# Rescheduling the sparse gathers, gate-tile loads, routing scratch and branch-gate projections of the hybrid block

A Trainium2 kernel in Tile, reviewed for correctness before it was run.

## The reference

~~~python
import math
import jax, jax.numpy as jnp
from jax import lax
import numpy as np
D_MODEL = 2048
BATCH = 1
SEQ = 512
DEPTH = 1
CHUNK = 64
Q_BLOCK = 128
EPS = 1e-6
A_HEADS = 8
A_HEAD_DIM = 64
A_V_DIM = 2 * A_HEAD_DIM
A_WIDTH = A_HEADS * A_V_DIM
QK_COLS = A_HEADS * 2 * A_HEAD_DIM
G_GROUPS = 8
G_CHUNK = 128
G_GROUP_DIM = 128
G_WIDTH = G_GROUPS * G_GROUP_DIM
N_BRANCHES = 2
IN_COLS = 2 * QK_COLS + A_WIDTH + 2 * G_WIDTH + N_BRANCHES * D_MODEL
SPLITS = [QK_COLS, 2 * QK_COLS, 2 * QK_COLS + A_WIDTH, 2 * QK_COLS + A_WIDTH + 2 * G_WIDTH]
P_HEADS = 8
P_NKEYS = 128
P_NEXPERTS = P_NKEYS * P_NKEYS
P_KEY_DIM = 256
P_HALF = P_KEY_DIM // 2
P_TOPK = 16
P_TOKEN_BLOCK = 128
kernel_name = "hybrid_diffattn_gmlp_peer_block"
def rmsnorm(x, g):
    xf = x.astype(jnp.float32)
    y = xf * lax.rsqrt(jnp.mean(xf * xf, axis=-1, keepdims=True) + EPS)
    return (y * g.astype(jnp.float32)).astype(x.dtype)
def alibi_slopes(n_heads):
    return jnp.asarray(2.0 ** (-8.0 * np.arange(1, n_heads + 1) / n_heads), dtype=jnp.float32)
def diff_attention(q, k, v, lam, subln_gain, lam_init):
    S = q.shape[1]
    scale = A_HEAD_DIM ** -0.5
    slopes = alibi_slopes(A_HEADS)
    outs = []
    for qb in range(S // Q_BLOCK):
        q0 = qb * Q_BLOCK
        kv = q0 + Q_BLOCK
        qi = q[:, q0:kv]
        kj = k[:, :kv]
        vj = v[:, :kv]
        s = jnp.einsum('bqhmd,bkhmd->bhmqk', qi, kj).astype(jnp.float32) * scale
        tpos = jnp.arange(q0, kv)
        spos = jnp.arange(kv)
        dist = jnp.abs(tpos[:, None] - spos[None, :]).astype(jnp.float32)
        bias = -slopes[:, None, None, None] * dist
        mask = (spos[None, :] // CHUNK) <= (tpos[:, None] // CHUNK)
        s = jnp.where(mask, s + bias, -jnp.inf)
        p = jax.nn.softmax(s, axis=-1)
        attn = p[:, :, 0] - lam * p[:, :, 1]
        outs.append(jnp.einsum('bhqk,bkhd->bqhd', attn.astype(v.dtype), vj))
    o = jnp.concatenate(outs, axis=1)
    return rmsnorm(o, subln_gain) * (1.0 - lam_init)
def spatial_gating(z, v_gain, w_s, b_s):
    B, S, _ = z.shape
    u, vv = z[..., :G_WIDTH], z[..., G_WIDTH:]
    vv = rmsnorm(vv, v_gain).reshape(B, S // G_CHUNK, G_CHUNK, G_GROUPS, G_GROUP_DIM)
    tri = jnp.tril(jnp.ones((G_CHUNK, G_CHUNK), dtype=bool))
    ws = jnp.where(tri[None], w_s, jnp.zeros_like(w_s))
    sv = jnp.einsum('gts,bnsgc->bntgc', ws, vv) + b_s.T[None, None, :, :, None]
    return u * sv.reshape(B, S, G_WIDTH)
def peer(h, w_q, sub_keys, u_emb, v_emb):
    B, S, D = h.shape
    T = B * S
    ht = h.reshape(T, D)
    q = (ht @ w_q).reshape(T, P_HEADS, 2, P_HALF)
    s = jnp.einsum('thpd,pnd->thpn', q, sub_keys).astype(jnp.float32)
    v1, i1 = lax.top_k(s[:, :, 0], P_TOPK)
    v2, i2 = lax.top_k(s[:, :, 1], P_TOPK)
    cand = (v1[..., :, None] + v2[..., None, :]).reshape(T, P_HEADS, P_TOPK * P_TOPK)
    cidx = (i1[..., :, None] * P_NKEYS + i2[..., None, :]).reshape(T, P_HEADS, P_TOPK * P_TOPK)
    top, pos = lax.top_k(cand, P_TOPK)
    eidx = jnp.take_along_axis(cidx, pos, axis=-1)
    gate = jax.nn.softmax(top, axis=-1)
    nb = T // P_TOKEN_BLOCK
    xs = ht.reshape(nb, P_TOKEN_BLOCK, D)
    ids = eidx.reshape(nb, P_TOKEN_BLOCK, P_HEADS * P_TOPK)
    gs = gate.reshape(nb, P_TOKEN_BLOCK, P_HEADS * P_TOPK)
    def block(args):
        xb, ib, gb = args
        u = u_emb[ib]
        a = jnp.einsum('td,tkd->tk', xb, u).astype(jnp.float32)
        act = jax.nn.gelu(a, approximate=False) * gb
        v = v_emb[ib]
        return jnp.einsum('tk,tkd->td', act.astype(v.dtype), v)
    out = lax.map(block, (xs, ids, gs))
    return out.reshape(B, S, D)
def setup_inputs(seed: int = 0) -> dict:
    key = jax.random.key(seed)
    ks = jax.random.split(key, 20)
    f32 = jnp.float32
    nrm = lambda k, shape, s: jax.random.normal(k, shape, f32) * s
    L = DEPTH
    return {
        "x": nrm(ks[0], (BATCH, SEQ, D_MODEL), 1.0),
        "attn_norm": 1.0 + nrm(ks[1], (L, D_MODEL), 0.02),
        "w_in": nrm(ks[2], (L, D_MODEL, IN_COLS), D_MODEL ** -0.5),
        "diff_lambda": nrm(ks[3], (L, 4, A_HEAD_DIM), 0.1),
        "diff_subln": 1.0 + nrm(ks[4], (L, A_V_DIM), 0.02),
        "gmlp_norm": 1.0 + nrm(ks[5], (L, G_WIDTH), 0.02),
        "gmlp_ws": nrm(ks[6], (L, G_GROUPS, G_CHUNK, G_CHUNK), G_CHUNK ** -0.5),
        "gmlp_bs": 1.0 + nrm(ks[7], (L, G_GROUPS, G_CHUNK), 0.01),
        "w_branch_a": nrm(ks[8], (L, A_WIDTH, D_MODEL), A_WIDTH ** -0.5),
        "w_branch_b": nrm(ks[9], (L, G_WIDTH, D_MODEL), G_WIDTH ** -0.5),
        "w_out": nrm(ks[10], (L, D_MODEL, D_MODEL), D_MODEL ** -0.5),
        "ffn_norm": 1.0 + nrm(ks[11], (L, D_MODEL), 0.02),
        "peer_wq": nrm(ks[12], (L, D_MODEL, P_HEADS * P_KEY_DIM), D_MODEL ** -0.5),
        "peer_subkeys": nrm(ks[13], (L, 2, P_NKEYS, P_HALF), P_HALF ** -0.5),
        "peer_u": nrm(ks[14], (L, P_NEXPERTS, D_MODEL), D_MODEL ** -0.5),
        "peer_v": nrm(ks[15], (L, P_NEXPERTS, D_MODEL), P_HEADS ** -0.5),
        "final_norm": 1.0 + nrm(ks[16], (D_MODEL,), 0.02),
    }
def reference(x, attn_norm, w_in, diff_lambda, diff_subln, gmlp_norm, gmlp_ws, gmlp_bs,
              w_branch_a, w_branch_b, w_out, ffn_norm, peer_wq, peer_subkeys, peer_u, peer_v,
              final_norm):
    B, S, _ = x.shape
    for l in range(DEPTH):
        h = rmsnorm(x, attn_norm[l])
        proj = h @ w_in[l]
        q, k, v, z, gate = jnp.split(proj, SPLITS, axis=-1)
        q = q.reshape(B, S, A_HEADS, 2, A_HEAD_DIM)
        k = k.reshape(B, S, A_HEADS, 2, A_HEAD_DIM)
        v = v.reshape(B, S, A_HEADS, A_V_DIM)
        lam_init = 0.8 - 0.6 * math.exp(-0.3 * l)
        lp = diff_lambda[l].astype(jnp.float32)
        lam = jnp.exp(jnp.sum(lp[0] * lp[1])) - jnp.exp(jnp.sum(lp[2] * lp[3])) + lam_init
        o_a = diff_attention(q, k, v, lam, diff_subln[l], lam_init).reshape(B, S, A_WIDTH)
        o_b = spatial_gating(jax.nn.gelu(z, approximate=False), gmlp_norm[l], gmlp_ws[l], gmlp_bs[l])
        g = jax.nn.sigmoid(gate.astype(jnp.float32)).astype(x.dtype).reshape(B, S, N_BRANCHES, D_MODEL)
        merged = g[:, :, 0] * (o_a @ w_branch_a[l]) + g[:, :, 1] * (o_b @ w_branch_b[l])
        x = x + merged @ w_out[l]
        x = x + peer(rmsnorm(x, ffn_norm[l]), peer_wq[l], peer_subkeys[l], peer_u[l], peer_v[l])
    return rmsnorm(x, final_norm)
_first_inputs = setup_inputs
def setup_inputs(seed=0):
    import zlib
    import numpy as np
    out = dict(_first_inputs(seed))
    spreads = {}
    factors = {'diff_lambda': 5.688,
     'diff_subln': 93.175,
     'gmlp_norm': 163.488,
     'gmlp_bs': 200.0,
     'final_norm': 24.669,
     'ffn_norm': 31.573}
    for name, (base, spread) in spreads.items():
        noise = np.random.default_rng([zlib.crc32(name.encode()), seed]).standard_normal(out[name].shape)
        drawn = base * np.exp(spread * noise) if base else spread * noise
        out[name] = __import__('jax').numpy.asarray(drawn.astype(out[name].dtype))
    for name, factor in factors.items():
        out[name] = (out[name] * factor).astype(out[name].dtype)
    return out
_narrow_inputs = setup_inputs
def setup_inputs(seed=0):
    out = dict(_narrow_inputs(seed))
    wider = {'diff_subln': 3.79, 'gmlp_norm': 3.83, 'gmlp_bs': 4.62, 'final_norm': 3.28}
    for name, times in wider.items():
        mean = out[name].mean()
        out[name] = (mean + times * (out[name] - mean)).astype(out[name].dtype)
    return out
_drawn_inputs = setup_inputs
def setup_inputs(seed=0):
    import zlib
    import numpy as np
    out = dict(_drawn_inputs(seed))
    spreads = {}
    factors = {}
    for name, (base, spread) in spreads.items():
        noise = np.random.default_rng([zlib.crc32(name.encode()), seed]).standard_normal(out[name].shape)
        drawn = base * np.exp(spread * noise) if base else spread * noise
        out[name] = __import__('jax').numpy.asarray(drawn.astype(out[name].dtype))
    for name, factor in factors.items():
        out[name] = (out[name] * factor).astype(out[name].dtype)
    return out
~~~

## The kernel before

This version passed the check below.

Parts that the change does not touch are left out, as marked.

~~~python
import math
from contextlib import ExitStack
import concourse.bass as bass
import concourse.tile as tile
from concourse import mybir
from concourse.masks import make_identity
F32 = mybir.dt.float32
BF16 = mybir.dt.bfloat16
F32R = mybir.dt.float32r
I32 = mybir.dt.int32
U32 = mybir.dt.uint32
AF = mybir.ActivationFunctionType
OP = mybir.AluOpType
AX = mybir.AxisListType
PSUM = bass.MemoryType.PSUM
DRAM = bass.MemoryType.DRAM
P = 128
D = 2048
T = 512
NT = T // P
KT = D // P
EPS = 1e-6
HEADS = 8
GROUPS = 8
TOPK = 16
NEXP = 16384
NE = NEXP // P
LAM_INIT = 0.8 - 0.6 * math.exp(0.0)
NEG = -3.0e38
LB = NT - 1
LN = LB * P
XG = ((P, 64), (P + 64, 32))
XN = sum(n for _, n in XG)
T0 = P + XN
TD = T - T0
SLOTS = HEADS * TOPK
XSETS = [SLOTS * n // P for _, n in XG]
SETS = SLOTS + sum(XSETS)
VG = 8
GSTEP = 4
GBUF = 4
CAND = 80
GCH = 16
NCH = TD // GCH
DIRECT = 1
Q0, K0, Z0, G0 = 0, 8, 16, 24
V_NAT, Z_NAT, O_NAT = 0, 2, 4
EQ, EK, EU, EG, EW = 0, 2, 4, 6, 14
def hybrid_block(ctx, tc, x, attn_norm, attn_col, w_in, diff_lambda, diff_subln, gmlp_norm, gmlp_row, wsT, gmlp_bs,
# ... lines 50 to 53 left out
    const = ctx.enter_context(tc.tile_pool(name="const", bufs=1))
    dram = ctx.enter_context(tc.tile_pool(name="dram", bufs=1, space=DRAM))
    small = ctx.enter_context(tc.tile_pool(name="small", bufs=2))
    ident = const.tile([P, P], F32, name="ident")
    make_identity(nc, ident)
    mhalf = const.tile([P, 1], F32, name="mhalf")
    nc.gpsimd.memset(mhalf, -0.5)
    subln = const.tile([P, 1], F32, name="subln")
    nc.gpsimd.dma_start(subln, diff_subln)
    gcol = const.tile([P, KT], F32, name="gcol")
    nc.gpsimd.dma_start(gcol, attn_col)
    gmn = const.tile([P, GROUPS], F32, name="gmn")
    nc.gpsimd.dma_start(gmn, gmlp_norm)
    iota_i = const.tile([P, P], I32, name="iota_i")
    nc.gpsimd.iota(iota_i, pattern=[[1, P]], base=0, channel_multiplier=0)
    iota_f = const.tile([P, P], F32, name="iota_f")
    nc.vector.tensor_copy(iota_f, iota_i)
    folds = []
    for _, n in XG:
        f = const.tile([P, P], F32, name=f"fold{n}")
# ... lines 74 to 79 left out
    x1_d = dram.tile([T, D], F32, name="x1_d")
    h2x_d = dram.tile([XN, D], F32, name="h2x_d")
    ga_d = dram.tile([NE // 2, P, 2, TD], F32, name="ga_d")
    g_d = dram.tile([NCH, P, NE, GCH], F32, name="g_d")
    def rsqrt(ss, n, scale, name, meanwhile=None):
        v = small.tile([P, n], F32, name=name + "v")
        y = small.tile([P, n], F32, name=name + "y")
        t = small.tile([P, n], F32, name=name + "t")
# ... lines 88 to 101 left out
    wp = ctx.enter_context(tc.tile_pool(name="wp", bufs=3))
    main = ExitStack()
    hp = main.enter_context(tc.tile_pool(name="hp", bufs=1, side="right"))
    pt_pool = main.enter_context(tc.tile_pool(name="pt", bufs=2, space=PSUM))
    pp_pool = main.enter_context(tc.tile_pool(name="pp", bufs=3, space=PSUM))
    def pp_tile(name="pp"):
        return pp_pool.tile([P, T], F32, tag="pp", name=name)
    def pt_tile(name="pt"):
        return pt_pool.tile([P, NT, P], F32, tag="pt", name=name)
# ... lines 111 to 113 left out
    pace = [lambda: newest[0]]
    def fix_pace(of):
        pace[0] = of
    more, loads = [None], [0]
    def load_raw(src, shape):
        i = loads[0]
        loads[0] += 1
        if more[0] is not None and i % 7 in (1, 3, 5):
            raw = more[0].tile(shape, F32, tag="raw", name="raw", bufs=3)
        else:
            raw = wp.tile(shape, F32, tag="raw", name="raw", bufs=4)
        nc.sync.dma_start(raw, src)
        return raw
    def load_split_ap(src, shape):
        raw = load_raw(src, shape)
        hi = wp.tile(shape, F32R, tag="wh", name="wh")
        nc.scalar.copy(hi, raw)
        lo = wp.tile(shape, F32R, tag="wl", name="wl")
# ... lines 132 to 144 left out
    last_mm = [None]
    def project(src, xx, name="pp", cuts=1):
        ps = pp_tile(name)[:, :LN]
        ws = [load_split(src, half) for half in range(2)]
# ... lines 149 to 177 left out
    def transpose4(src, after=None):
        pt = pt_tile()
        n = src.shape[-1] // P
        for j in range(n):
            got = nc.tensor.transpose(pt[:, j, :], src[:, j * P:(j + 1) * P], ident)
            if after is not None:
                tc.add_manual_dep(got.ins, after.ins.name, queued, reason="behind the next projection")
        return pt[:, :n, :]
    def split_pair(pair, at, src):
        hi, lo = (t[at] for t in pair)
        nc.scalar.copy(hi, src)
        split_low(lo, src, hi)
    def operand(pool, nk, n, name, tags=("", "")):
        return tuple(pool.tile([P, nk, n], F32R, name=name + c, **({"tag": t} if t else {}))
                     for c, t in zip("HL", tags))
    def row_scale(scr, src):
        ss = small.tile([P, 1], F32, name="ss")
        nc.scalar.activation(scr, src, AF.Square, accum_out=ss)
        return rsqrt(ss, 1, 1.0 / D, "nr")
    def square_sum(pool, ss, src):
        scr = pool.tile([P, 512], BF16, name="sqs", bufs=1)
        nc.scalar.activation(scr, src, AF.Square, accum_out=ss)
    def norm_columns(hn, src, r, gain, tb, pair):
        for q in range(KT // 4):
            qs = slice(q * 512, (q + 1) * 512)
            nc.vector.scalar_tensor_tensor(hn[:, qs], src[:, qs], r, gain[:, qs],
                                           op0=OP.mult, op1=OP.mult)
            split_pair(pair, (slice(None), slice(4 * q, 4 * q + 4), slice(tb * P, (tb + 1) * P)),
                       transpose4(hn[:, qs]))
    def turned(pair, at, src):
        for q in range(src.shape[-1] // 512):
            split_pair(pair, (slice(None), slice(at + 4 * q, at + 4 * q + 4), slice(None)),
                       transpose4(src[:, 512 * q:512 * q + 512]))
    keep = ctx.enter_context(tc.tile_pool(name="keep", bufs=1, reuse_waits="tile"))
    slot_e = keep.tile([P, SLOTS], I32, name="slot_e")
    slot_g = keep.tile([P, SLOTS], F32, name="slot_g")
    slot_a = keep.tile([P, SLOTS], F32, name="slot_a")
    xslot_e = [keep.tile([P, n], I32, name=f"xslot_e{n}") for n in XSETS]
    xslot_g = [keep.tile([P, n], F32, name=f"xslot_g{n}") for n in XSETS]
    xslot_a = [keep.tile([P, n], F32, name=f"xslot_a{n}") for n in XSETS]
    h2n = keep.tile([P, D], F32, name="h2n")
    acc0 = h2n
    h2x, accx, rows = [], [], {}
    items = [(table, g, s) for groups in ([-1], range(len(XG))) for table in (u_emb, v_emb)
             for g in groups for s in range(SLOTS if g < 0 else XSETS[g])]
    U_END = 2 * SLOTS + sum(XSETS)
    AT_U, AT_V = 240, 240 + 2 * NE
    knots = [(14, 0), (AT_U, 212), (AT_V - 8, U_END), (AT_V, U_END), (AT_V + 222, len(items))]
    taken, eaten = [0], [0]
    def due(at):
        for (t0, n0), (t1, n1) in zip(knots, knots[1:]):
            if at < t1:
                return max(n0, n0 + (at - t0) * (n1 - n0) // (t1 - t0))
        return len(items)
    def column(i, tiles, x):
        _, g, s = items[i]
        return (tiles if g < 0 else x[g])[:, s:s + 1]
    def sparse_step(at, folded=None):
        while eaten[0] < min(taken[0], due(at - GBUF)):
            i = eaten[0]
            table, g, s = items[i]
            row, a = rows.pop(i), column(i, slot_a, xslot_a)
            behind = pace[0]()
            if table is u_emb:
                used = nc.vector.scalar_tensor_tensor(row, row, 1.0, h2n if g < 0 else h2x[g],
                                                      op0=OP.mult, op1=OP.mult, accum_out=a)
            else:
# ... lines 245 to 249 left out
            if at < AT_U:
                tc.add_manual_dep(used.ins, behind.ins.name, queued, reason="behind the splits of its lead")
# ... lines 252 to 257 left out
        while taken[0] < min(due(at), eaten[0] + GBUF, len(items)):
# ... lines 259 to 261 left out
            row = gat.tile([P, D], F32, tag="gat", name="gat")
# ... lines 263 to 265 left out
            tc.add_manual_dep(got.ins, pace[0]().ins.name, paced,
# ... lines 267 to 270 left out
    def lists(pool, tb):
        return (pool.tile([P, 2 * HEADS, TOPK], F32, tag=f"tv{tb % 2}", name=f"tv{tb}"),
                pool.tile([P, 2 * HEADS, TOPK], U32, tag=f"ti{tb % 2}", name=f"ti{tb}"),
                pool.tile([P, HEADS, TOPK], F32, tag=f"cv{tb % 2}", name=f"cv{tb}"),
                pool.tile([P, HEADS, TOPK], U32, tag=f"ci{tb % 2}", name=f"ci{tb}"))
# ... lines 276 to 281 left out
    def top_keys(pool, tb, n, src):
        tv, ti = top[tb][:2]
        scr = pool.tile([P, P], F32, name="tscr", bufs=2)
        top16(tv[:, n, :], ti[:, n, :], src, scr)
    def candidates(pool, tb, h0=0, n=HEADS):
        tv = top[tb][0]
        a, b = tv[:, 2 * h0:2 * (h0 + n):2, :], tv[:, 2 * h0 + 1:2 * (h0 + n):2, :]
        cand = pool.tile([P, n, CAND], F32, name=f"cand{n}")
# ... lines 290 to 296 left out
    def top_pairs(pool, tb, h, cand=None):
# ... lines 298 to 300 left out
        scr = pool.tile([P, CAND], F32, name="cscr")
        top16(cv[:, h, :], ci[:, h, :], cand, scr)
    def places(pool, pos):
        def whole(name, *args, **ops):
            u = pool.tile([P, P], U32, name="ru")
            nc.vector.tensor_scalar(u, pos, *args, **ops)
            f = pool.tile([P, P], F32, name=name)
# ... lines 308 to 311 left out
        down = pool.tile([P, P], F32, name="down")
        nc.vector.scalar_tensor_tensor(down, part, 9.0, col, op0=OP.is_equal, op1=OP.mult)
        nc.vector.tensor_sub(col, col, down)
        row = pool.tile([P, P], F32, name="rf0")
# ... lines 316 to 320 left out
    def route(rtp, gbp, tb):
        if tb > DIRECT:
# ... lines 323 to 329 left out
            for c in range(0, P, n):
                nc.gpsimd.dma_start(h2x[g][c:c + n, :], h2x_d[t0 - P:t0 - P + n, :])
            cands = candidates(rtp, tb)
            yield 1.0
            for h in range(HEADS):
                top_pairs(rtp, tb, h, cands[:, h, :])
                yield 1.0
        tv, ti, cv, ci = top[tb]
        gate = slot_g.rearrange("p (h k) -> p h k", h=HEADS) if tb == 0 else \
            rtp.tile([P, HEADS, TOPK], F32, name="gate")
        nc.vector.tensor_tensor(gate, cv, cv[:, :, 0:1].to_broadcast([P, HEADS, TOPK]),
                                op=OP.subtract)
        yield 1.8
        nc.scalar.activation(gate, gate, AF.Exp)
        yield 1.8
        gs = small.tile([P, HEADS], F32, name="gs")
        nc.vector.tensor_reduce(gs, gate, axis=AX.X, op=OP.add)
        nc.vector.reciprocal(gs, gs)
        nc.vector.tensor_mul(gate, gate, gs.unsqueeze(2).to_broadcast([P, HEADS, TOPK]))
        tif = rtp.tile([P, 2 * HEADS, TOPK], F32, name="tif")
        nc.vector.tensor_copy(tif, ti)
        yield 1.5
        at = places(rtp, ci.rearrange("p a b -> p (a b)"))
        yield 2.0
        cols = []
        for p, rf in enumerate(at):
            sel = rtp.tile([P, HEADS, TOPK], F32, name=f"sel{p}")
            for hh_ in range(0, HEADS, 2):
                hs = slice(hh_, hh_ + 2)
                oh = rtp.tile([P, 2, TOPK, TOPK], F32, name="oh")
                ohf = oh.rearrange("p h k r -> p (h k) r")
                nc.vector.tensor_tensor(
                    ohf, rf[:, hs].rearrange("p h k -> p (h k)").unsqueeze(2).to_broadcast([P, 32, TOPK]),
                    iota_f[:, :TOPK].unsqueeze(1).to_broadcast([P, 32, TOPK]), op=OP.is_equal)
                nc.vector.tensor_tensor(
                    oh, oh, tif[:, 2 * hh_ + p:2 * hh_ + 4:2, :].unsqueeze(2).to_broadcast(
                        [P, 2, TOPK, TOPK]), op=OP.mult)
                nc.vector.tensor_reduce(sel[:, hs].rearrange("p h k -> p (h k)"), ohf, axis=AX.X, op=OP.add)
                yield 1.8
            cols.append(sel.rearrange("p h k -> p (h k)"))
        if tb <= 1:
            ef = rtp.tile([P, SLOTS], F32, name="ef")
# ... lines 372 to 375 left out
        if tb == 1:
            ei = rtp.tile([P, SLOTS], I32, name="ei")
            nc.vector.tensor_copy(ei, ef)
            gf = gate.rearrange("p a b -> p (a b)")
            for g, (t0, n) in enumerate(XG):
                m = XSETS[g]
                for j in range(P // n):
                    to, of = slice(j * n, (j + 1) * n), (slice(t0 - P, t0 - P + n), slice(j * m, (j + 1) * m))
                    nc.scalar.dma_start(xslot_e[g][to, :], ei[of])
                    nc.scalar.dma_start(xslot_g[g][to, :], gf[of])
        yield 1.8
        pt = pt_tile("prt")
        for j, t in enumerate(cols + [gate.rearrange("p a b -> p (a b)")]):
            nc.tensor.transpose(pt[:, j, :], t, ident)
        idx = gbp.tile([P, P], F32, name="idx")
        nc.scalar.copy(idx, pt[:, 0, :])
        away = gbp.tile([P, P], F32, name="away")
        nc.scalar.mul(away, pt[:, 1, :], -1.0)
        share = gbp.tile([P, 2, P], F32, name="share")
# ... lines 395 to 397 left out
        state[tb] = (idx, away, share)
    hh = operand(hp, KT, LN, "h", ("hH", "hL"))
    sparse = ExitStack()
    kv_stack, rt0_stack, early, ps_stack = ExitStack(), ExitStack(), ExitStack(), ExitStack()
    kvp = kv_stack.enter_context(tc.tile_pool(name="kv", bufs=1, side="right"))
    pS_pool = ps_stack.enter_context(tc.tile_pool(name="pS", bufs=1, space=PSUM))
    kE = kvp.tile([P, HEADS, P], F32, name="kE")
    vE = kvp.tile([P, HEADS * P], F32, name="vE")
    dist = kvp.tile([P, T], F32, name="dist")
    nlam = kvp.tile([P, 1], F32, name="nlam")
    def scores_to_attn(pool, h, pS, kv, name="s"):
        slope = 2.0 ** (-(h + 1))
        s = pool.tile([P, 2, kv], F32, tag=name, name=name)
        dsl = dist[:, T - kv:].unsqueeze(1).to_broadcast([P, 2, kv])
        nc.vector.scalar_tensor_tensor(s, dsl, -8.0 * slope, pS[:, :, :kv], op0=OP.mult, op1=OP.add)
        nb = small.tile([P, 2], F32, name="nb")
        nc.vector.tensor_reduce(nb, s, axis=AX.X, op=OP.max)
        nc.vector.tensor_scalar(nb, nb, -0.125, None, op0=OP.mult)
        zs = small.tile([P, 2], F32, name="zs")
# ... lines 417 to 419 left out
        rz = small.tile([P, 2], F32, name="rz")
# ... lines 421 to 426 left out
    def weighted_values(pool, attn, po, values):
        nb = len(values)
        pt = transpose4(attn)
        aT = pool.tile([P, nb, P], F32, tag="aT", name="aT")
# ... lines 431 to 433 left out
    def head_norm(pool, po, pair, at, after=None):
        n = po.shape[1]
        o = pool.tile([P, n, P], F32, name="o")
        nc.scalar.copy(o, po)
        sq = pool.tile([P, n, P], F32, name="sq", bufs=1)
        nc.vector.tensor_mul(sq, o, o)
        ms = small.tile([P, n], F32, name="ms")
# ... lines 441 to 444 left out
        oT = pool.tile([P, n, P], F32, name="oT", bufs=1)
# ... lines 446 to 450 left out
    ea = early.enter_context(tc.tile_pool(name="ea", bufs=1))
    more[0] = early.enter_context(tc.tile_pool(name="more", bufs=1))
    x0 = ea.tile([P, D], F32, name="x0")
# ... lines 454 to 456 left out
    e2p = e2.enter_context(tc.tile_pool(name="e2", bufs=1))
# ... lines 458 to 465 left out
    with tc.tile_pool(name="e1", bufs=1) as e1:
        sqx = e1.tile([P, D], BF16, name="sqx")
        r0 = ea.tile([P, 1], F32, name="r0")
        nc.vector.tensor_copy(r0, row_scale(sqx, x0))
    with tc.tile_pool(name="et", bufs=2, reuse_waits="tile") as et, \
            tc.tile_pool(name="et1", bufs=1, reuse_waits="tile") as et1:
        dist_i = et1.tile([P, T], I32, name="dist_i")
# ... lines 473 to 476 left out
        dl = et1.tile([P, 4, 64], F32, name="dl")
        nc.gpsimd.dma_start(dl.rearrange("p a b -> p (a b)"), bcast_rows(diff_lambda, 256))
        lp = et1.tile([P, 2, 64], F32, name="lp")
        nc.vector.tensor_mul(lp, dl[:, 0::2, :], dl[:, 1::2, :])
        ls = et1.tile([P, 2], F32, name="ls")
        nc.vector.tensor_reduce(ls, lp, axis=AX.X, op=OP.add)
        le = et1.tile([P, 2], F32, name="le")
# ... lines 484 to 486 left out
        gmr = et1.tile([P, GROUPS * P], F32, name="gmr")
        nc.gpsimd.dma_start(gmr, bcast_rows(gmlp_row, GROUPS * P))
        wsE = et1.tile([P, GROUPS, P], F32, name="wsE")
# ... lines 490 to 492 left out
        bsE = et1.tile([P, GROUPS], F32, name="bsE")
        nc.gpsimd.dma_start(bsE, gmlp_bsT)
        qE = et1.tile([P, HEADS, P], F32, name="qE")
        def heads_of(src, dst, c):
            nat = et.tile([P, 512], F32, name="nat")
            nc.scalar.mul(nat, row_product(src, hE, "qk"), r0)
            nc.vector.tensor_copy(dst[:, 4 * c:4 * c + 4, :], transpose4(nat))
        def early_heads(c):
            po = pS_pool.tile([P, NT, P], F32, tag="po", name="po")
            for h in range(4 * c, 4 * c + 4):
                pS = pS_pool.tile([P, 2, T], F32, tag="pS", name="pS")
# ... lines 504 to 514 left out
        vv = et1.tile([P, GROUPS * P], F32, name="vv")
        ssq = et1.tile([P, 2], F32, name="vsq")
# ... lines 517 to 521 left out
        ss = small.tile([P, 1], F32, name="vss")
# ... lines 523 to 525 left out
        for c in range(2):
            ut = et.tile([P, 4, P], F32, name="utE")
# ... lines 528 to 533 left out
            ob = et.tile([P, 4, P], F32, name="obE", bufs=1)
# ... lines 535 to 538 left out
    with tc.tile_pool(name="em", bufs=1, reuse_waits="tile") as em, \
            tc.tile_pool(name="em2", bufs=2, reuse_waits="tile") as em2:
        mE = em.tile([P, D], F32, name="mE")
        gainL = em.tile([P, D], F32, name="gainL")
        nc.gpsimd.dma_start(gainL, bcast_rows(attn_norm, D))
        xts = []
        def fetch(b):
            xts.append(em.tile([P, D], F32, name="xt"))
            nc.gpsimd.dma_start(xts[b], x[(b + 1) * P:(b + 2) * P, :])
        def norm_late(b):
            hn = em.tile([P, D], F32, name="hnL")
# ... lines 550 to 553 left out
        for br in range(2):
            for c in range(4):
                cs = slice(512 * c, 512 * c + 512)
                sg = em2.tile([P, 512], F32, name="sgE")
# ... lines 558 to 567 left out
    rt0 = rt0_stack.enter_context(tc.tile_pool(name="rt0", bufs=1, side="right", reuse_waits="tile"))
    with tc.tile_pool(name="ew", bufs=1, reuse_waits="tile") as ew, \
            tc.tile_pool(name="ew2", bufs=2, reuse_waits="tile") as ew2:
        gain = ew.tile([P, D], F32, name="gainE")
        nc.gpsimd.dma_start(gain, bcast_rows(ffn_norm, D))
        skE = ew.tile([P, 2, P], F32, name="skE")
        nc.gpsimd.dma_start(skE, skT)
        ssq = ew.tile([P, 4], F32, name="xsq")
# ... lines 576 to 580 left out
        ss = small.tile([P, 1], F32, name="x1s")
        nc.vector.tensor_reduce(ss, ssq, axis=AX.X, op=OP.add)
        h2P = e2p.tile([P, KT, P], F32, tag="eH", name="h2P")
# ... lines 584 to 589 left out
        for c in range(4):
            nat = ew2.tile([P, 512], F32, name="natq")
            nc.scalar.copy(nat, row_product(e_nat[EW + c], h2P, "wq"))
            qt = ew2.tile([P, 4, P], F32, name="qtE")
            nc.scalar.copy(qt, transpose4(nat))
            pt = pt_tile("psc")
            for j in range(4):
                mm(pt[:, j, :], qt[:, j, :], skE[:, j % 2, :], start=True, stop=True)
            for j in range(4):
                top_keys(rt0, 0, 4 * c + j, pt[:, j, :])
# ... lines 600 to 607 left out
    gat = ctx.enter_context(tc.tile_pool(name="gat", bufs=GBUF, reuse_waits="tile"))
    late[0] = 0
    branch = ExitStack()
    def branch_tiles(i):
        return operand(branch.enter_context(tc.tile_pool(name=f"abp{i}", bufs=1)), 8, LN, f"ab{i}")
    aa = branch_tiles(0)
    with tc.tile_pool(name="att", bufs=2, reuse_waits="tile") as att, \
            tc.tile_pool(name="att1", bufs=1, reuse_waits="tile") as att1:
        tail = None
        for h in range(HEADS):
            ps = project(w_in[Q0 + h], hh, "qk")
            q = att.tile([P, LN], F32, name="q")
            nc.scalar.copy(q, ps)
            ps = project(w_in[K0 + h], hh, "qk")
            if tail is not None:
                head_norm(att, *tail, last_mm[0])
            k = att.tile([P, LN], F32, name="k")
            nc.scalar.copy(k, ps)
            if h % 4 == 0:
                vN = att1.tile([P, LB, 4 * P], F32, name="vN")
                pS = pS_pool.tile([P, 2, T], F32, tag="pS", name="pv")
                banks = [pp_tile("pv"), pp_tile("pv"), pS[:, 0, :]]
                project_rows(w_nat[V_NAT + h // 4], hh, banks)
                for b in range(LB):
                    nc.scalar.copy(vN[:, b, :], banks[b])
            po = pS_pool.tile([P, NT, P], F32, tag="po", name="po")
            for qb in range(LB):
                kv = (qb + 2) * P
                pS = pS_pool.tile([P, 2, T], F32, tag="pS", name="pS")
                for m in range(2):
                    ms = slice(m * 64, (m + 1) * 64)
                    qs = q[ms, qb * P:(qb + 1) * P]
                    mm(pS[:, m, :P], qs, kE[ms, h, :], start=True, stop=True)
                    mm(pS[:, m, P:kv], qs, k[ms, :kv - P], start=True, stop=True)
                hs = slice(h % 4 * P, h % 4 * P + P)
                weighted_values(att, scores_to_attn(att, h, pS, kv), po[:, qb, :],
                                [vE[:, h * P:(h + 1) * P]] + [vN[:, b, hs] for b in range(qb + 1)])
            tail = (po[:, :LB, :], aa, (slice(None), h))
        head_norm(att, *tail)
    ps_stack.close()
    kv_stack.close()
    mid = ExitStack()
    mgp = mid.enter_context(tc.tile_pool(name="mgp", bufs=1, side="right", reuse_waits="tile"))
    mT = mgp.tile([P, KT, LN], F32, name="mT")
    def merge(br, pair):
        with tc.tile_pool(name="gt", bufs=2, reuse_waits="tile") as gt:
            def unit(n):
                sg = gt.tile([P, LN], F32, name="sg")
                nc.scalar.activation(sg, project(w_in[G0 + KT * br + n], hh, "gate"), AF.Sigmoid)
                return sg
            ahead = [unit(0)]
            for n in range(KT):
                if n + 1 < KT:
                    ahead.append(unit(n + 1))
                sg = ahead[n]
                hi, lo = load_split(w_ab[n], br)
                pb = pp_tile("branch")[:, :LN]
                mm3(pb, hi, lo, *pair, 0, True, True, 0, LN)
                if br == 0:
                    nc.vector.tensor_mul(mT[:, n, :], sg, pb)
                else:
                    nc.vector.tensor_mul(sg, sg, pb)
                    nc.vector.tensor_add(mT[:, n, :], mT[:, n, :], sg)
    merge(0, aa)
    branch.close()
    bb = branch_tiles(1)
    with tc.tile_pool(name="gm", bufs=2, reuse_waits="tile") as gm, \
            tc.tile_pool(name="gm1", bufs=1, reuse_waits="tile") as gm1, \
            tc.tile_pool(name="pn", bufs=3, reuse_waits="tile", space=PSUM) as pn_pool:
        ws = gm1.tile([P, GROUPS, P], F32, name="ws")
        nc.gpsimd.dma_start(ws, wsT)
        nc.gpsimd.affine_select(out=ws, in_=ws, compare_op=OP.is_ge, fill=0.0, base=0,
                                pattern=[[0, GROUPS], [1, P]], channel_multiplier=-1)
        bs = gm1.tile([P, GROUPS, P], F32, name="bs")
        nc.gpsimd.dma_start(bs.rearrange("p a b -> p (a b)"), bcast_rows(gmlp_bs, GROUPS * P))
        vv = gm1.tile([P, LB, GROUPS * P], F32, name="vvL")
        ssq = gm1.tile([P, LB, 2], F32, name="vsqL")
        for c in range(2):
            cs = slice(512 * c, 512 * c + 512)
            banks = [pn_pool.tile([P, T], F32, name="pn") for b in range(LB)]
            project_rows(w_nat[Z_NAT + c], hh, banks)
            for b in range(LB):
                nc.scalar.activation(vv[:, b, cs], banks[b], AF.Gelu)
                square_sum(gm, ssq[:, b, c:c + 1], vv[:, b, cs])
        ss = small.tile([P, LB], F32, name="vssL")
# ... lines 693 to 696 left out
        for g in range(GROUPS):
            ps = project(w_in[Z0 + g], hh, "uu")
            ut = gm.tile([P, LN], F32, name="ut", bufs=1)
            nc.scalar.activation(ut, ps, AF.Gelu)
            pt = pt_tile("psv")
            for b in range(LB):
                mm(pt[:, b, :], vv[:, b, g * P:(g + 1) * P], ws[:, g, :], start=True, stop=True)
            ob = gm.tile([P, LB, P], F32, name="ob", bufs=1)
            nc.vector.scalar_tensor_tensor(
# ... lines 706 to 708 left out
            nc.vector.tensor_mul(obf, obf, ut)
            split_pair(bb, (slice(None), g), obf)
    merge(1, bb)
    branch.close()
    mm_pair = operand(hp, KT, LN, "m", ("hH", "hL"))
    for n in range(KT):
        split_pair(mm_pair, (slice(None), n), mT[:, n, :])
    mid.close()
    with tc.tile_pool(name="res", bufs=1, reuse_waits="tile") as res, \
            tc.tile_pool(name="res2", bufs=2, reuse_waits="tile") as res2, \
            tc.tile_pool(name="pn", bufs=3, reuse_waits="tile", space=PSUM) as pn_pool:
        x1 = res.tile([P, LB, D], F32, name="x1")
        ssq = res.tile([P, LB, 4], F32, name="ssq")
        nc.scalar.dma_start(x1, x[P:, :].rearrange("(b p) d -> p b d", p=P))
        gain = res.tile([P, D], F32, name="gain2")
        nc.gpsimd.dma_start(gain, bcast_rows(ffn_norm, D))
        for c in range(4):
            cs = slice(512 * c, 512 * c + 512)
            banks = [pp_tile("wo") if c % 2 else pn_pool.tile([P, T], F32, name="pn") for b in range(LB)]
            project_rows(w_nat[O_NAT + c], mm_pair, banks)
# ... lines 729 to 731 left out
        ss = small.tile([P, LB], F32, name="x1sL")
# ... lines 733 to 735 left out
        for b in range(LB):
            nc.gpsimd.dma_start(x1_d[(b + 1) * P:(b + 2) * P, :], x1[:, b, :])
            hn = res2.tile([P, D], F32, name="hn2")
# ... lines 739 to 741 left out
    gap = ctx.enter_context(tc.tile_pool(name="gap", bufs=2, reuse_waits="tile"))
    gb_stack, rt = ExitStack(), ExitStack()
    gbp = gb_stack.enter_context(tc.tile_pool(name="gbp", bufs=2, reuse_waits="tile"))
    rtp = rt.enter_context(tc.tile_pool(name="rtp", bufs=1, reuse_waits="tile"))
    pg_pool = main.enter_context(tc.tile_pool(name="pg", bufs=3, reuse_waits="tile", space=PSUM))
    sk = rtp.tile([P, 2, P], F32, name="sk")
    nc.gpsimd.dma_start(sk, skT)
    spp = sparse.enter_context(tc.tile_pool(name="spp", bufs=1, side="right"))
    score = {tb: spp.tile([P, 2 * HEADS, P], F32, name=f"score{tb}") for tb in range(1 + DIRECT, NT)}
# ... lines 751 to 753 left out
    def weights(k):
        while len(raws) < min(k + 7, len(feed)):
            src, shape = feed[len(raws)]
            raws.append(wp.tile(shape, F32, tag="raw", name="raw", bufs=4))
# ... lines 758 to 763 left out
    def split_next():
        src, shape = raws[len(halves)], feed[len(halves)][1]
        hi = wp.tile(shape, F32R, tag="wh", name="wh")
        nc.scalar.copy(hi, src)
        lo = wp.tile(shape, F32R, tag="wl", name="wl")
# ... lines 769 to 771 left out
    for n in range(2 * HEADS):
        ps = project(w_q[n], hh, "wq", 2 if n == 0 else 1)
        qt = rtp.tile([P, LN], F32, name="qt", bufs=2)
# ... lines 775 to 787 left out
    def gate_ones(td):
        idx, away, share = state[(T0 + td) // P]
        at = (T0 + td) % P
        hot = gbp.tile([P, GSTEP, P], F32, name="hot", bufs=3)
# ... lines 792 to 795 left out
    def gate_scale(g):
        g["og"] = gbp.tile([P, GSTEP, P], F32, name="og")
        for j in range(GSTEP):
            at = slice(g["at"] + j, g["at"] + j + 1)
            off = gbp.tile([P, P], F32, name="off", bufs=4)
# ... lines 801 to 803 left out
    def gate_matmul(g):
        g["pg"] = pg_pool.tile([P, GSTEP, P], F32, name="pgt")
        for j in range(GSTEP):
            mm(g["pg"][:, j, :], g["hot"][:, j, :], g["og"][:, j, :], start=True, stop=True)
    def gate_out(g):
        at = g["td"] % GCH
        if at == 0:
            built.append(gbp.tile([P, NE, GCH], F32, tag="gs", name="gs", bufs=2))
# ... lines 812 to 837 left out
    def routes():
        for tb in range(1, NT):
            yield from route(rtp, gbp, tb)
    rgen, ggen = routes(), gates()
    credit = 0.0
    fix_pace(lambda: halves[-1][2])
    ordered = ExitStack()
    ordered.enter_context(tc.manual_schedule())
    def finish(i, ps):
        ga = gap.tile([P, TD], F32, name="ga")
        nc.scalar.activation(ga, ps, AF.Gelu)
        nc.scalar.dma_start(ga_d[i // 2][:, i % 2, :], ga)
    NG = NE // VG
    blocks = [(a, min(TD, a + P - (T0 + a) % P)) for a in [0] + [c for c in range(1, TD) if (T0 + c) % P == 0]]
    nb = len(blocks)
    gas, gms, As, pools = {}, {}, {}, {}
    def load_ga(u):
        if u < 4 * NG:
            gas[u] = pools["vp"].tile([P, 2, TD], F32, name="vga", bufs=4)
            nc.sync.dma_start(gas[u], ga_d[u])
    def load_g(grp):
        if grp < NG:
            gms[grp] = pools["vp"].tile([P, NCH, VG, GCH], F32, name="vg", bufs=2)
            nc.scalar.dma_start(
                gms[grp], g_d[:, :, grp * VG:(grp + 1) * VG, :].rearrange("c p e t -> p c e t"))
    def gated(u):
        if u < 4 * NG:
            for j in range(2):
                av = gas[u][:, j, :].rearrange("p (c t) -> p c t", c=NCH)
                nc.vector.tensor_tensor(av, av, gms[u // 4][:, :, 2 * (u % 4) + j, :], op=OP.mult)
    def split_gated(u):
        if u < 4 * NG:
            grp, e0 = u // 4, 2 * (u % 4)
            pool = pools["accp" if grp % 2 else "vp"]
            for j in range(2):
                aH = pool.tile([P, TD], F32R, tag=f"aH{e0 + j}", name="aH", bufs=1)
                nc.scalar.copy(aH, gas[u][:, j, :])
                aL = pool.tile([P, TD], F32R, tag=f"aL{e0 + j}", name="aL", bufs=1)
                split_low(aL, gas[u][:, j, :], aH)
                As[grp, e0 + j] = aH, aL
    def open_pool(name, side, bufs=1):
        pools[name] = ctx.enter_context(
            tc.tile_pool(name=name, bufs=bufs, side=side, reuse_waits="tile"))
    before = None
    for i in range(NE):
        ps = pp_tile("pa")[:, :TD]
        for half in range(2):
            hi, lo = weights(2 * i + half)
            mm3(ps, hi, lo, *hh, 8 * half, half == 0, half == 1, XN, LN)
            step = 2 * i + half
            if ggen is not None and next(ggen, "end") == "end":
                ggen = None
            sparse_step(AT_U + step)
            if half == 0 and before is not None:
                finish(*before)
            if half == 1 and rgen is not None:
                credit += 0.0 if i < 2 else 1.8
                while credit > 0 and rgen is not None:
                    cost = next(rgen, None)
                    if cost is None:
                        rgen = None
                        rt.close()
                    else:
                        credit -= cost
            if "vp" not in pools and rgen is None and ggen is None:
                gb_stack.close()
                open_pool("vp", "left")
                opened = step
                load_g(0)
            elif "vp" in pools:
                u, odd = divmod(step - opened - 2, 2)
                if 0 <= u < 4 and not odd:
                    load_ga(u)
                if 4 <= u < 8 and not odd:
                    gated(u - 4)
                if 4 <= u < 8 and odd:
                    split_gated(u - 4)
                    load_ga(u)
                if u == 5 and not odd:
                    load_g(1)
        before = i, ps
    finish(*before)
    assert (0, VG - 1) in As and eaten[0] >= U_END, (eaten, U_END)
    sparse.close()
    main.close()
    open_pool("accp", "right")
    accp = pools["accp"]
    with tc.tile_pool(name="pv", bufs=4, space=PSUM, reuse_waits="tile") as pv_pool, \
            tc.tile_pool(name="py", bufs=4, space=PSUM, reuse_waits="tile") as py_pool:
        accT = accp.tile([P, KT, TD], F32, name="accT")
        for g in range(len(XG)):
            accx.append(accp.tile([P, D], F32, name=f"accx{g}"))
        fgain = accp.tile([P, D], F32, name="fgain")
        sums = accp.tile([P, nb, 4], F32, name="sums")
        nc.gpsimd.memset(sums, 0.0)
        for a, g in zip(xslot_a, xslot_g):
            nc.scalar.activation(a, a, AF.Gelu)
            nc.vector.tensor_mul(a, a, g)
        k, before = 2 * NE, None
        last = KT * (NG - 1)
        ys, yps = [], {}
        def settle(step, pv):
            grp, n = divmod(step, KT)
            if grp == 0:
# ... lines 942 to 944 left out
        def turn(n):
            q = n // 4
            if n % 4 == 0:
                for b in range(nb):
                    yps[b] = py_pool.tile([P, 4, P], F32, name="yps")
            for b, (c0, c1) in enumerate(blocks):
                nc.tensor.transpose(yps[b][:c1 - c0, n % 4, :], accT[:, n, c0:c1], ident)
        def gather_out(q):
            cs = slice(512 * q, 512 * q + 512)
            for b, (c0, c1) in enumerate(blocks):
                y = ys[b][:c1 - c0, cs]
                nc.vector.tensor_add(y, y, yps[b][:c1 - c0].rearrange("p a b -> p (a b)"))
                scr = accp.tile([P, 512], BF16, name="sqs", bufs=2)
# ... lines 958 to 963 left out
        def finish_rows(acc, t0, n, before):
            for _ in before():
                yield
            scr = gat.tile([P, D], F32, tag="gat", name="gat")
            ss = small.tile([P, 1], F32, name="ss")
            nc.scalar.activation(scr, acc, AF.Square, accum_out=ss)
            yield
            v = small.tile([P, 1], F32, name="nrv")
            y = small.tile([P, 1], F32, name="nry")
            t = small.tile([P, 1], F32, name="nrt")
# ... lines 974 to 984 left out
        def add_first():
            first = gat.tile([P, D], F32, tag="gat", name="gat")
# ... lines 987 to 991 left out
        def fold_rows(accx, fold):
            yield
            for q in range(4):
                cs = slice(512 * q, 512 * q + 512)
                ps = py_pool.tile([P, 4, P], F32, name="yps").rearrange("p a b -> p (a b)")
                mm(ps, fold, accx[:, cs], start=True, stop=True)
                nc.scalar.copy(accx[:, cs], ps)
                if q % 2:
                    yield
        ends = []
        def folded(g):
            ends.append(finish_rows(accx[g], *XG[g], lambda: fold_rows(accx[g], folds[g])))
        for step in range(KT * NG):
            grp, n = divmod(step, KT)
            u, w = divmod(step, 4)
            hi, lo = weights(k)
            k += 1
            pv = pv_pool.tile([P, TD], F32, name="pvt")
            for j in range(VG):
                aH, aL = As[grp, j]
                mm(pv, hi[:, j, :], aH, start=j == 0, stop=False)
                mm(pv, hi[:, j, :], aL, start=False, stop=False)
                mm(pv, lo[:, j, :], aH, start=False, stop=j == VG - 1)
            if w == 0:
                if n == 0:
                    load_g(grp + 2)
                gated(u + 4)
            elif w == 1:
                split_gated(u + 4)
                load_ga(u + 8)
            if before is not None:
                settle(*before)
                if before[0] >= last:
                    turn(before[0] - last)
                    if before[0] % 4 == 3:
                        gather_out((before[0] - last) // 4)
            before = step, pv
            if step == 1:
                for g, (t0, n) in enumerate(XG):
                    nc.gpsimd.memset(accx[g], 0.0)
                    nc.scalar.dma_start(accx[g][:n, :], x1_d[t0:t0 + n, :])
            if step == 8:
                nc.scalar.dma_start(fgain, bcast_rows(final_norm, D))
            if step == 20:
                ends.append(finish_rows(acc0, 0, P, add_first))
            ends[:] = [e for e in ends if next(e, "end") != "end"]
            sparse_step(AT_V + step, folded)
            if step == last:
                for b, (c0, c1) in enumerate(blocks):
                    ys.append(gat.tile([P, D], F32, tag="gat", name="gat"))
                    nc.scalar.dma_start(ys[b][:c1 - c0, :], x1_d[T0 + c0:T0 + c1, :])
        assert eaten[0] == len(items) and not ends, (eaten, len(items))
        settle(*before)
        turn(KT - 1)
        gather_out(3)
        ss = small.tile([P, nb], F32, name="fs")
        nc.vector.tensor_reduce(ss, sums, axis=AX.X, op=OP.add)
        r = rsqrt(ss, nb, 1.0 / D, "fr", lambda: final_gain(slice(1536, D)))
        for b, (c0, c1) in enumerate(blocks):
            y = ys[b]
# ... lines 1052 to 1061 left out
_ARGS = ["x", "attn_norm", "attn_col", "w_in", "diff_lambda", "diff_subln", "gmlp_norm", "gmlp_row", "wsT",
# ... lines 1063 to 1100 left out
def kernel(**inputs):
# ... lines 1102 to 1105 left out
    for name, a in _layout(inputs).items():
        arrays[f"in_{name}"] = a
        aps.append(nc.dram_tensor(f"in_{name}", a.shape, mybir.dt.from_np(a.dtype),
                                  kind="ExternalInput").ap())
    out = nc.dram_tensor("out_y", (T, D), F32, kind="ExternalOutput").ap()
# ... lines 1111 to 1115 left out
~~~

## The change

The change evens out engine load around the two dense PEER phases. Sixteen of the first block's value gathers move into the second phase, and its row finish moves from step 20 to step 44 to follow them. The gate loads are cut into six parts and, with the small slot copies, move from the ScalarE queue to the GpSimd queue. The one-hot routing scratch becomes bf16 for faster VectorE passes, and the first two gate projections of the merge are issued before the last head's normalisation so TensorE has work there.

~~~diff
--- before.py
+++ after.py
@@ -217,13 +217,16 @@
     xslot_a = [keep.tile([P, n], F32, name=f"xslot_a{n}") for n in XSETS]
     h2n = keep.tile([P, D], F32, name="h2n")
     acc0 = h2n
     h2x, accx, rows = [], [], {}
-    items = [(table, g, s) for groups in ([-1], range(len(XG))) for table in (u_emb, v_emb)
-             for g in groups for s in range(SLOTS if g < 0 else XSETS[g])]
-    U_END = 2 * SLOTS + sum(XSETS)
+    EARLY_V = 112
+    items = [(u_emb, -1, s) for s in range(SLOTS)] + [(v_emb, -1, s) for s in range(EARLY_V)]
+    items += [(u_emb, g, s) for g in range(len(XG)) for s in range(XSETS[g])]
+    U_END = len(items)
+    items += [(v_emb, -1, s) for s in range(EARLY_V, SLOTS)]
+    items += [(v_emb, g, s) for g in range(len(XG)) for s in range(XSETS[g])]
     AT_U, AT_V = 240, 240 + 2 * NE
-    knots = [(14, 0), (AT_U, 212), (AT_V - 8, U_END), (AT_V, U_END), (AT_V + 222, len(items))]
+    knots = [(14, 0), (AT_U, 212), (AT_V - 8, U_END), (AT_V, U_END), (AT_V + 238, len(items))]
     taken, eaten = [0], [0]
     def due(at):
         for (t0, n0), (t1, n1) in zip(knots, knots[1:]):
             if at < t1:
@@ -345,9 +348,9 @@
         gs = small.tile([P, HEADS], F32, name="gs")
         nc.vector.tensor_reduce(gs, gate, axis=AX.X, op=OP.add)
         nc.vector.reciprocal(gs, gs)
         nc.vector.tensor_mul(gate, gate, gs.unsqueeze(2).to_broadcast([P, HEADS, TOPK]))
-        tif = rtp.tile([P, 2 * HEADS, TOPK], F32, name="tif")
+        tif = rtp.tile([P, 2 * HEADS, TOPK], BF16, name="tif")
         nc.vector.tensor_copy(tif, ti)
         yield 1.5
         at = places(rtp, ci.rearrange("p a b -> p (a b)"))
         yield 2.0
@@ -355,9 +358,9 @@
         for p, rf in enumerate(at):
             sel = rtp.tile([P, HEADS, TOPK], F32, name=f"sel{p}")
             for hh_ in range(0, HEADS, 2):
                 hs = slice(hh_, hh_ + 2)
-                oh = rtp.tile([P, 2, TOPK, TOPK], F32, name="oh")
+                oh = rtp.tile([P, 2, TOPK, TOPK], BF16, name="oh")
                 ohf = oh.rearrange("p h k r -> p (h k) r")
                 nc.vector.tensor_tensor(
                     ohf, rf[:, hs].rearrange("p h k -> p (h k)").unsqueeze(2).to_broadcast([P, 32, TOPK]),
                     iota_f[:, :TOPK].unsqueeze(1).to_broadcast([P, 32, TOPK]), op=OP.is_equal)
@@ -380,10 +383,10 @@
             for g, (t0, n) in enumerate(XG):
                 m = XSETS[g]
                 for j in range(P // n):
                     to, of = slice(j * n, (j + 1) * n), (slice(t0 - P, t0 - P + n), slice(j * m, (j + 1) * m))
-                    nc.scalar.dma_start(xslot_e[g][to, :], ei[of])
-                    nc.scalar.dma_start(xslot_g[g][to, :], gf[of])
+                    nc.gpsimd.dma_start(xslot_e[g][to, :], ei[of])
+                    nc.gpsimd.dma_start(xslot_g[g][to, :], gf[of])
         yield 1.8
         pt = pt_tile("prt")
         for j, t in enumerate(cols + [gate.rearrange("p a b -> p (a b)")]):
             nc.tensor.transpose(pt[:, j, :], t, ident)
@@ -610,8 +613,13 @@
     branch = ExitStack()
     def branch_tiles(i):
         return operand(branch.enter_context(tc.tile_pool(name=f"abp{i}", bufs=1)), 8, LN, f"ab{i}")
     aa = branch_tiles(0)
+    gt = branch.enter_context(tc.tile_pool(name="gt", bufs=3, reuse_waits="tile"))
+    def unit(gt, br, n):
+        sg = gt.tile([P, LN], F32, name="sg")
+        nc.scalar.activation(sg, project(w_in[G0 + KT * br + n], hh, "gate"), AF.Sigmoid)
+        return sg
     with tc.tile_pool(name="att", bufs=2, reuse_waits="tile") as att, \
             tc.tile_pool(name="att1", bufs=1, reuse_waits="tile") as att1:
         tail = None
         for h in range(HEADS):
@@ -642,24 +650,20 @@
                 hs = slice(h % 4 * P, h % 4 * P + P)
                 weighted_values(att, scores_to_attn(att, h, pS, kv), po[:, qb, :],
                                 [vE[:, h * P:(h + 1) * P]] + [vN[:, b, hs] for b in range(qb + 1)])
             tail = (po[:, :LB, :], aa, (slice(None), h))
+        ahead = [unit(gt, 0, n) for n in range(2)]
         head_norm(att, *tail)
     ps_stack.close()
     kv_stack.close()
     mid = ExitStack()
     mgp = mid.enter_context(tc.tile_pool(name="mgp", bufs=1, side="right", reuse_waits="tile"))
     mT = mgp.tile([P, KT, LN], F32, name="mT")
-    def merge(br, pair):
-        with tc.tile_pool(name="gt", bufs=2, reuse_waits="tile") as gt:
-            def unit(n):
-                sg = gt.tile([P, LN], F32, name="sg")
-                nc.scalar.activation(sg, project(w_in[G0 + KT * br + n], hh, "gate"), AF.Sigmoid)
-                return sg
-            ahead = [unit(0)]
+    def merge(br, pair, gt, ahead):
+        if True:
             for n in range(KT):
-                if n + 1 < KT:
-                    ahead.append(unit(n + 1))
+                if n + 1 < KT and n + 1 >= len(ahead):
+                    ahead.append(unit(gt, br, n + 1))
                 sg = ahead[n]
                 hi, lo = load_split(w_ab[n], br)
                 pb = pp_tile("branch")[:, :LN]
                 mm3(pb, hi, lo, *pair, 0, True, True, 0, LN)
@@ -667,9 +671,9 @@
                     nc.vector.tensor_mul(mT[:, n, :], sg, pb)
                 else:
                     nc.vector.tensor_mul(sg, sg, pb)
                     nc.vector.tensor_add(mT[:, n, :], mT[:, n, :], sg)
-    merge(0, aa)
+    merge(0, aa, gt, ahead)
     branch.close()
     bb = branch_tiles(1)
     with tc.tile_pool(name="gm", bufs=2, reuse_waits="tile") as gm, \
             tc.tile_pool(name="gm1", bufs=1, reuse_waits="tile") as gm1, \
@@ -707,9 +711,10 @@
                 op0=OP.mult, op1=OP.add)
             obf = ob.rearrange("p a b -> p (a b)")
             nc.vector.tensor_mul(obf, obf, ut)
             split_pair(bb, (slice(None), g), obf)
-    merge(1, bb)
+    gt = branch.enter_context(tc.tile_pool(name="gt", bufs=3, reuse_waits="tile"))
+    merge(1, bb, gt, [unit(gt, 1, 0)])
     branch.close()
     mm_pair = operand(hp, KT, LN, "m", ("hH", "hL"))
     for n in range(KT):
         split_pair(mm_pair, (slice(None), n), mT[:, n, :])
@@ -854,13 +859,16 @@
     def load_ga(u):
         if u < 4 * NG:
             gas[u] = pools["vp"].tile([P, 2, TD], F32, name="vga", bufs=4)
             nc.sync.dma_start(gas[u], ga_d[u])
-    def load_g(grp):
+    GPART = 3
+    def load_g(grp, part):
         if grp < NG:
-            gms[grp] = pools["vp"].tile([P, NCH, VG, GCH], F32, name="vg", bufs=2)
-            nc.scalar.dma_start(
-                gms[grp], g_d[:, :, grp * VG:(grp + 1) * VG, :].rearrange("c p e t -> p c e t"))
+            if part == 0:
+                gms[grp] = pools["vp"].tile([P, NCH, VG, GCH], F32, name="vg", bufs=2)
+            c = slice(part * GPART, part * GPART + GPART)
+            nc.gpsimd.dma_start(
+                gms[grp][:, c], g_d[c, :, grp * VG:(grp + 1) * VG, :].rearrange("c p e t -> p c e t"))
     def gated(u):
         if u < 4 * NG:
             for j in range(2):
                 av = gas[u][:, j, :].rearrange("p (c t) -> p c t", c=NCH)
@@ -902,20 +910,23 @@
             if "vp" not in pools and rgen is None and ggen is None:
                 gb_stack.close()
                 open_pool("vp", "left")
                 opened = step
-                load_g(0)
+                load_g(0, 0)
             elif "vp" in pools:
-                u, odd = divmod(step - opened - 2, 2)
+                part = step - opened
+                if part < NCH // GPART:
+                    load_g(0, part)
+                elif part < 2 * (NCH // GPART):
+                    load_g(1, part - NCH // GPART)
+                u, odd = divmod(step - opened - 8, 2)
                 if 0 <= u < 4 and not odd:
                     load_ga(u)
                 if 4 <= u < 8 and not odd:
                     gated(u - 4)
                 if 4 <= u < 8 and odd:
                     split_gated(u - 4)
                     load_ga(u)
-                if u == 5 and not odd:
-                    load_g(1)
         before = i, ps
     finish(*before)
     assert (0, VG - 1) in As and eaten[0] >= U_END, (eaten, U_END)
     sparse.close()
@@ -1011,11 +1022,11 @@
                 aH, aL = As[grp, j]
                 mm(pv, hi[:, j, :], aH, start=j == 0, stop=False)
                 mm(pv, hi[:, j, :], aL, start=False, stop=False)
                 mm(pv, lo[:, j, :], aH, start=False, stop=j == VG - 1)
+            if n < NCH // GPART:
+                load_g(grp + 2, n)
             if w == 0:
-                if n == 0:
-                    load_g(grp + 2)
                 gated(u + 4)
             elif w == 1:
                 split_gated(u + 4)
                 load_ga(u + 8)
@@ -1031,9 +1042,10 @@
                     nc.gpsimd.memset(accx[g], 0.0)
                     nc.scalar.dma_start(accx[g][:n, :], x1_d[t0:t0 + n, :])
             if step == 8:
                 nc.scalar.dma_start(fgain, bcast_rows(final_norm, D))
-            if step == 20:
+            if step == 44:
+                assert eaten[0] >= U_END + SLOTS - EARLY_V, eaten
                 ends.append(finish_rows(acc0, 0, P, add_first))
             ends[:] = [e for e in ends if next(e, "end") != "end"]
             sparse_step(AT_V + step, folded)
             if step == last:
~~~

## The check

The check is the build for the chip, then a run in the instruction-level simulator with its race detector on. The run must end, and the outputs must be finite and agree with the reference within bounds. The ways it can end:

A. it passes
B. a data race: two accesses to the same memory (SBUF, PSUM or DRAM) that nothing orders, a PSUM bank conflict among them
C. a semaphore race: a wait that different increments can meet, or an increment or clear that is not ordered with a wait and can change what the wait sees
D. deadlock or hang: instructions wait on each other for ever, whether the build finds the cycle, the simulator stops, or the run times out
E. NaN or inf turns up in an output or on the way
F. wrong values: finite, but they differ from the reference by more than the check allows
G. a read of memory that was never written or still holds another tile's data, or an access out of bounds
H. the build refuses the kernel: no space, an operand or instruction that the hardware rules do not allow, or a check of the builder such as low-precision accumulation
I. the chip stops the program with an error

## The review, before the run

**Item order and counts.** `SLOTS`=128 and `XSETS`=[64, 32]. The new list is 128 u, 112 v, 96 extra u (`U_END`=336), 16 v and 96 extra v, 448 in all. Each table and slot still appears once. `acc0 = h2n` is still written only after the 128 u items that read it, and accumulation order per accumulator is unchanged.

At the end of the first phase `due(491)`=336, so `eaten[0] >= U_END` holds. At second-phase step 44, `eaten` is `due(AT_V+39)` = 336 + 39·112//238 = 354. The new assert needs 352, so `add_first` follows every write of `acc0` by a v item.

**Extra slots consumed earlier.** This is the place that deserves the least trust. The first extra u row is gathered at step 58 (was 80) and eaten at step 62 (was 84). By the credit of 1.8 per pair of steps, the `xslot_e` copies are segment 13 of `route(1)`, run at i=13, step 27. That is safe.

`h2x[0]` is loaded in `route(2)`, apparently after 16 `top_keys` segments that begin at i=15. At 1.3 each the load lands at step 53. Only a cost near 2 would be too late. `top_pairs` on 80 columns is charged 1.0, so 1.0 to 1.5 is likely for 128 columns. For `h2x[1]` the margin is far larger (about step 111 against 190).

**`gat` slots (4).** The new rate is 112/238 per step, so at most two rows are outstanding over the four-step lag. Two rows, `first` and `scr` make four.

At step 240, item 446 is eaten before the three `ys` tiles are created. Item 447 holds the fourth slot and is eaten at step 242. The last `finish_rows` takes `scr` around step 246 in that slot. The generator has 13 turns (243 to 255). The visible part uses four yields, and the hidden remainder would need more than eight to break `not ends`.

**PSUM `py` (4 banks).** The last fold now overlaps `turn`, which holds three `yps`. Each fold tile is emptied by `nc.scalar.copy(accx[:, cs], ps)` before the next is needed, so one free bank suffices.

**Gate loads.** `NCH`=18 and `GPART`=3 give six exact parts. Group 0 loads at `opened`+0..5 and group 1 at +6..11, and `gated(0)` first reads at +16. In the second phase, `load_g(grp + 2, n)` reuses the slot of group `grp`, whose last `gated` was issued during `grp-1`. The partial writes are disjoint, and Tile orders them before the reads. `n` is rebound by the `XG` loop only after its use.

`split_gated(3)` now comes at `opened`+23 instead of +17, so `opened` must be at most 232. Two steps per gate group would give about 220. The generator is hidden, so this is a residual build-assert risk.

**bf16 scratch.** Indices are at most 127 and one-hots are 0 or 1, all exact in bf16. `tensor_reduce` writes fp32 `sel` with one nonzero term, so neither rounding nor a low-precision accumulation refusal applies.

**DMA queue moves.** `ei`, `gf`, `g_d` and the `xslot` tiles remain Tile-tracked, so completion waits follow the new queue. Only SBUF and DRAM are touched.

**Gate projections ahead.** `ahead` holds two `sg` tiles in three slots. `n + 1 >= len(ahead)` prevents a duplicate unit, and each later trip has two live. The projection count, and so the sparse pacing, is unchanged. `gt` closes after `att` and before `abp`, so the stack order holds.

**SBUF space.** `gt` adds 3 × 1.5 KiB beside `att`. By a rough sum, the pools outside the branch take about 135 KiB, `abp0` 24, `kv` 10 and `att` 30 to 34. That is 199 to 203 KiB, or about 204 to 208 with `gt`. The Trainium skill's SBUF page gives about 208 KiB usable. It is close at the upper end but probably fits.

**Deadlock.** In the manually ordered part the waits seem to point backwards in code order, except that a raw load, on the sync queue, waits for the split that frees its slot. In the scheduled part, `pp`, `wh` and `wl` are used as by any consecutive projections.

A 85%, B 2%, C 1%, D 2%, E 1%, F 2%, G 2%, H 5%, I 0%.

Forecast: A

## The result

The version passed the check. It also gave the right result on a Trainium2 chip.

## Which parts matter

Each of these was run through the same check:

- the change without its part at lines 359 to 385 (from `oh = rtp.tile([P, 2, TOPK, TOPK], F32, name="oh")`) of the kernel before: passed the check

## Why

The run shows that the whole version holds. The version without the edits at lines 359 to 385 (the bf16 `oh` and the queue of the `xslot` copies) passed too, so those edits were not needed for the pass. No other part was left out in a run; the slips below are reasoning, not run.

**Order of the items.** The list is 128 u, 112 v, 96 extra u, 16 v and 96 extra v. The extra u rows stay before `U_END` = 336, and `eaten[0] >= U_END` is asserted before `sparse.close()` and before the `Gelu` over `xslot_a`. The finish of `acc0` had to move. At step 44, `eaten` is 336 + 39·112//238 = 354, and the assert needs 352. At the old step 20 it would be 336 + 15·112//238 = 343, nine value rows short: the new assert would stop the build, and without it the finish would start before those rows were added, which would give wrong values.

**Extra rows earlier.** The first extra row is gathered at step 58 and eaten at step 62. The visible yields of `route(1)` put the `xslot_e` copies at `i` = 13, step 27. The load of `h2x[0]` lies in a part whose opening lines are left out. The pass shows that it came in time, not by how much.

**`gat` slots.** Four steps at 112/238 leave at most two rows outstanding, so `first` and `scr` fit in `GBUF` = 4. At step 240 item 446 has been eaten, the three `ys` tiles take slots, and item 447 holds the fourth until step 242. A steeper knot leaving three rows outstanding could, if `first` and `scr` hold slots together, put a slot's release behind its waiter in code order. That could deadlock. A last knot beyond `AT_V + 251` would fail `eaten[0] == len(items)`.

**Gate loads.** `NCH` = 18 and `GPART` = 3 give six parts that cover the tile. A `GPART` of 4 would give `NCH // GPART` = 4 parts and leave two chunks unwritten before `gated` reads them. `load_g(grp + 2, n)` reuses the slot of group `grp`, whose last `gated` came in group `grp - 1` (for group 0, in the first phase). `split_gated(3)` falls at `opened` + 23, so the passing assert on `(0, VG - 1)` bounds `opened` to 232.

**Gate projections.** `n + 1 >= len(ahead)` skips the unit already made. Without it, branch gate 1 would be appended twice, and every later `sg = ahead[n]` would be one gate behind. At most two of the three `sg` slots are live in the merge.

**bf16.** Indices reach at most 127 and the one-hots are 0 or 1, all exact in bf16. Each reduction has at most one nonzero term and writes fp32 `sel`. Forming the combined expert index, up to 16383, in bf16 would have rounded it.

**Unsettled.** The exact SBUF total, the value of `opened` and the margin of `h2x[0]` are not shown. No timing is shown either, so whether the schedule is faster is open.

## On a chip

The chip run that is reported gave the right result, so correctness was confirmed there as well, though nothing shown says how often or how fast it ran. What stays open is timing: the Trainium skill's SBUF page says descriptors for DMAs issued from GpSimd can be held up while VectorE runs in a 2-port mode, and this change moves the gate loads and slot copies to that queue.

## The review in hindsight

The forecast was right. The deciding step was to turn the schedule into numbers: "336 + 39·112//238 = 354" and "The new assert needs 352", steps 58 and 62 for the first extra row against step 27 for the slot copies, and the count of four `gat` slots around step 240. These closed the assert, the early read of `xslot_e` and the slot wait from visible lines.

It named the `h2x[0]` load as the place of least trust and put the cost at which it would be too late near 2 per segment. That bound was not right: by the same count, 16 segments at anything above about 1.8 each would put the load at step 63 or later, but the gather loop, in lines left out, takes no extra row before its `h2x` is there. The real cost is in lines left out; the pass confirms that the load came before its reader.

The weakest step was the SBUF sum, "about 204 to 208 with `gt`", against about 208 usable. As a rough sum whose upper end reached the limit, it could not close the question; the build did that. The review marked it as rough and kept 5% on H, which matches what it knew.

## What to carry to other kernels

When a paced work list is reordered, recompute at which step each item is taken and eaten, and compare that with the step that writes its inputs and the step that finishes its accumulator. When one load is cut into parts, check that the part size divides the count and that the last part is issued before the first reader. When a tail is stretched, recount the slots that it shares with later tiles at every step where they overlap. When scratch goes to bf16, check the largest integer it holds.
